# A change to a kernel

A Trainium2 kernel in raw Bass. Each change is traced through the code before it is run; then its result is given, and at the end why.

## The inputs

From the reference program:

~~~python
D_MODEL = 1024
BATCH = 1
SEQ = 256
DEPTH = 1
DEC_BATCH = 8
DEC_SEQ = 4
PAST_LEN = 2048
PAGE_SIZE = 128
A_HEADS = 8
A_HEAD_DIM = 64
A_WIDTH = A_HEADS * A_HEAD_DIM
DILATED = ((128, 1), (512, 4), (2048, 16))
WIN_MAX = max(w for w, _ in DILATED)
QB = 128
POOL_WINDOWS = (2, 4, 8, 16)
POOL_GROUPS = len(POOL_WINDOWS)
B_WIDTH = D_MODEL - A_WIDTH
POOL_GROUP_DIM = B_WIDTH // POOL_GROUPS
POOL_STATE = max(POOL_WINDOWS) - 1
MIX_IN = 3 * A_WIDTH + B_WIDTH
MIX_OUT = A_WIDTH + B_WIDTH
N_MEM = 256
X_HEADS = 4
X_HEAD_DIM = D_MODEL // X_HEADS
X_WIDTH = X_HEADS * X_HEAD_DIM
N_EXPERTS = 32
TOP_K = 4
D_FF = D_MODEL
SWIGLU_LIMIT = 7.0
SWIGLU_ALPHA = 1.702
MOE_BLOCK = 128
N_BUCKETS = 32
REL_MAX_DIST = WIN_MAX
RMS_EPS = 1e-6
NEG = -1e30
kernel_name = 'hybrid_dilated_pool_moe_decode_step'
_drawn_inputs = setup_inputs
def setup_inputs(seed: int = 0) -> dict:
    key = jax.random.key(seed)
    ks = iter(jax.random.split(key, 32))
    def nrm(shape, scale=1.0):
        return jax.random.normal(next(ks), shape, jnp.float32) * scale
    def gain(shape):
        return 1.0 + nrm(shape, 0.05)
    lb = min(WIN_MAX, PAST_LEN)
    return {
        'x_prompt': nrm((BATCH, SEQ, D_MODEL)),
        'x_sample': nrm((DEC_BATCH, DEC_SEQ, D_MODEL)),
        'cache_k_win': nrm((DEPTH, DEC_BATCH, lb, A_HEADS, A_HEAD_DIM)),
        'cache_v_win': nrm((DEPTH, DEC_BATCH, lb, A_HEADS, A_HEAD_DIM)),
        'state_pool': nrm((DEPTH, DEC_BATCH, POOL_STATE, B_WIDTH)),
        'cache_mem_k': nrm((DEPTH, DEC_BATCH, N_MEM, X_HEADS, X_HEAD_DIM)),
        'cache_mem_v': nrm((DEPTH, DEC_BATCH, N_MEM, X_HEADS, X_HEAD_DIM)),
        'mem_prompt': nrm((BATCH, N_MEM, D_MODEL)),
        'rel_bias': nrm((N_BUCKETS, A_HEADS), 0.5),
        'g_mix': gain((DEPTH, D_MODEL)),
        'w_in': nrm((DEPTH, D_MODEL, MIX_IN), D_MODEL ** -0.5),
        'w_pool': nrm((DEPTH, POOL_GROUPS, POOL_GROUP_DIM, POOL_GROUP_DIM), POOL_GROUP_DIM ** -0.5),
        'pool_scale': gain((DEPTH, B_WIDTH)),
        'w_out': nrm((DEPTH, MIX_OUT, D_MODEL), MIX_OUT ** -0.5),
        'g_mem': gain((DEPTH, D_MODEL)),
        'g_x': gain((DEPTH, D_MODEL)),
        'w_xq': nrm((DEPTH, D_MODEL, X_WIDTH), D_MODEL ** -0.5),
        'w_xk': nrm((DEPTH, D_MODEL, X_WIDTH), D_MODEL ** -0.5),
        'w_xv': nrm((DEPTH, D_MODEL, X_WIDTH), D_MODEL ** -0.5),
        'w_xo': nrm((DEPTH, X_WIDTH, D_MODEL), X_WIDTH ** -0.5),
        'g_ff': gain((DEPTH, D_MODEL)),
        'w_router': nrm((DEPTH, D_MODEL, N_EXPERTS), D_MODEL ** -0.5),
        'b_router': nrm((DEPTH, N_EXPERTS), 0.01),
        'w_gate_up': nrm((DEPTH, N_EXPERTS, D_MODEL, 2 * D_FF), D_MODEL ** -0.5),
        'b_gate_up': nrm((DEPTH, N_EXPERTS, 2 * D_FF), 0.01),
        'w_down': nrm((DEPTH, N_EXPERTS, D_FF, D_MODEL), D_FF ** -0.5),
        'b_down': nrm((DEPTH, N_EXPERTS, D_MODEL), 0.01),
        'g_final': gain((D_MODEL,)),
    }
def setup_inputs(seed=0):
    import zlib
    import numpy as np
    out = dict(_drawn_inputs(seed))
    spreads = {}
    factors = {'g_x': 3.142, 'b_gate_up': 8.0, 'b_down': 8.0}
    for name, (base, spread) in spreads.items():
        noise = np.random.default_rng([zlib.crc32(name.encode()), seed]).standard_normal(out[name].shape)
        drawn = base * np.exp(spread * noise) if base else spread * noise
        out[name] = __import__('jax').numpy.asarray(drawn.astype(out[name].dtype))
    for name, factor in factors.items():
        out[name] = (out[name] * factor).astype(out[name].dtype)
    return out
~~~

## The kernel

This version passes the check below. Parts that the changes do not touch are left out, as marked.

~~~python
import math
from contextlib import ExitStack
import concourse.bass as bass
import numpy as np
from concourse import mybir
P = 128
D = 1024
KC = D // P
SEQ, DEC_B, DEC_T = 256, 8, 4
NS = DEC_B * DEC_T
T = SEQ + NS
TOK = [(0, P), (P, P), (SEQ, NS)]
PAST = 2048
HEADS, HD = 8, 64
AW = HEADS * HD
NMEM, XH, XHD = 256, 4, 256
POOLW = (2, 4, 8, 16)
STATE = max(POOLW) - 1
# ... lines 19 to 25 left out
NEG = -1e30
EPS = 1e-6
BUCKETS = 32
TOEP = 384
# ... lines 30 to 45 left out
    toep = bias_rows(dist, np.where(ok, np.log(np.maximum(count, 1)), NEG))
    p = np.arange(P)
    far = 3 * (p // 4) + p % 4
    window = [bias_rows(512 - 4 * p, np.where(p % 4 == 0, math.log(2.0), 0.0)),
              bias_rows(2048 - 16 * far, np.where(p % 4 < 3, 0.0, NEG))]
# ... lines 51 to 53 left out
    fresh = [bias_rows(t - key_t, 0.0) for t in range(DEC_T)]
    kb, kt = np.arange(NS)[:, None] // DEC_T, np.arange(NS)[:, None] % DEC_T
    qb, qt = np.arange(NS)[None, :] // DEC_T, np.arange(NS)[None, :] % DEC_T
# ... lines 57 to 60 left out
    own = ((p[:, None] // 32 == p[:, None] // 8 % 4) & (p[:, None] % 8 == col[None, :] // HD)).astype(np.float32)
    diag = np.concatenate([own, (p[:, None] // 32 == np.arange(DEC_T)[None, :]).astype(np.float32)], 1)
# ... lines 63 to 78 left out
def build(nc, i, o):
    f32, bf16, u32, i32 = mybir.dt.float32, mybir.dt.bfloat16, mybir.dt.uint32, mybir.dt.int32
    ALU, ACT, AX = mybir.AluOpType, mybir.ActivationFunctionType, mybir.AxisListType
    ds = bass.ds
    ctx = ExitStack()
    with ctx:
        def sb(name, shape, dt=f32):
            return ctx.enter_context(nc.sbuf_tensor(name, shape, dt))
        def sem(name):
            return ctx.enter_context(nc.semaphore(name))
        toep_dram = nc.dram_tensor("toep_dram", (P, HEADS, TOEP), f32, kind="Internal").ap()
        wide = sb("wide", [P, KC, 2 * D])
        slim = sb("slim", [P, KC, D])
        x = sb("x", [P, 3, D])
        hn = sb("hn", [P, 3, D])
# ... lines 94 to 99 left out
        ident = sb("ident", [P, P])
# ... lines 101 to 103 left out
        gff = sb("gff", [P, KC])
        small = sb("small", [P, 440])
        eps = sb("eps", [P, 1])
        meansq = sb("meansq", [P, 41])
# ... lines 108 to 116 stand in the diff
        vn = att[:, 3072:4608].rearrange("p (t n) -> p t n", n=AW)
        qkvn = att[:, 0:4608].rearrange("p (c t n) -> p c t n", c=3, n=AW)
        qT = att[:, 4608:5760].rearrange("p (c n) -> p c n", n=T)
        kT = att[:, 5760:6912].rearrange("p (c n) -> p c n", n=T)
        UP = STATE + SEQ
        uP = att[:, 6912:6912 + 4 * UP].rearrange("p (g n) -> p g n", n=UP)
        bias = att[:, 8000:10048].rearrange("p (h n) -> p h n", n=SEQ)
        mvf = mv[:, :, :].rearrange("p t n -> p (t n)")
        dT = mvf[:, 0:1152].rearrange("p (g n) -> p g n", n=T)
# ... lines 126 to 128 left out
        mkTf = mkT[:, :, :].rearrange("p k n -> p (k n)")
        cb = mkTf[0:33, 0:TOEP + 10 * P]
        rb = mkTf[0:33, 1300:1308]
        wr = mkTf[:, 0:256].rearrange("p (k n) -> p k n", n=EXPERTS)
        before = mkTf[:, 256:384]
        rbrep = att[0:33, 4608:5632].rearrange("p (h n) -> p h n", n=P)
        state = scr[0:DEC_B * STATE, 1024:1536]
        wpool = scr[:, 1536:2048].rearrange("p (g n) -> p g n", n=P)
# ... lines 137 to 142 left out
        S_ = [small[:, 128 * s:128 * s + 96].rearrange("p (k t h) -> p k t h", k=3, t=DEC_T) for s in range(2)]
        bs = att[:, 10048:10048 + 64]
        bsw = sb("bsw", [P, 3, DEC_T, HEADS])
        bfr = sb("bfr", [NS, DEC_B, DEC_T, HEADS])
# ... lines 147 to 151 left out
        mx = small[:, 256:288]
        gm = small[:, 288:320]
        zs = small[:, 320:352]
        zz = small[:, 352:384]
# ... lines 156 to 164 stand in the diff
        xown = hn[:, 0:2, :].rearrange("p t n -> p (t n)")[:, 0:D + 16]
        px = att[:, 4096:4352]
        pxT = att[:, 4608:5120].rearrange("p (m b n) -> p m b n", m=2, n=32)
        xkept = [wf[:, 12288 + 1024 * s:13312 + 1024 * s] for s in range(2)]
# ... lines 169 to 202 left out
        TURN = 7
# ... lines 204 to 206 left out
        def add(*name):
            jobs.append(name)
        for t in range(3):
            for h in range(2):
                add("tr1", t, h)
        for c in range(4):
# ... lines 213 to 229 stand in the diff
        add("s", 0, 0), add("s", 0, 1)
        FILL = {(b, lot): [] for b in range(DEC_B) for lot in range(2)}
        for t in range(2):
            for h in range(2):
                FILL[0, t].append(("trm", t, h))
        for n, (t, h) in enumerate([(0, 0), (0, 1), (1, 0), (1, 1)]):
# ... lines 236 to 258 stand in the diff
                add("trck", b, m, 0), add("trck", b, m, 1)
        for t in range(3):
            add("tr2", t, 0), add("tr2", t, 1)
        for c in range(8):
# ... lines 263 to 287 left out
        bank_full = [sem(f"bank_full{b}") for b in range(TURN)]
        bank_free = [sem(f"bank_free{b}") for b in range(TURN)]
        def place(name):
            n = number[name]
            return n % TURN, n // TURN
        def take(pe, *name):
            b, use = place(name)
            if use:
                pe.wait_ge(bank_free[b], use)
            return bank[b], bank_full[b]
        def product(eng, *name):
            b, use = place(name)
            eng.wait_ge(bank_full[b], use + 1)
            return bank[b], bank_free[b]
        def read_out(eng, *name):
            b, use = place(name)
            eng.wait_ge(bank_free[b], use + 1)
        loaded = {}
        def load(eng, name, out, in_):
            eng.dma_start(out, in_).then_inc(loaded[name], 16)
        for n in ("x0", "x1", "x2", "rel", "cbias", "cfresh", "cfirst", "ident", "before", "iota", "gcol", "wr",
                  "state", "wpool", "pscale", "toep", "mem", "expert", "diag", "xdiag", "braw0", "braw1", "braw2", "brow", "bdn",
                  "gfin"):
            loaded[n] = sem(f"loaded_{n}")
# ... lines 312 to 315 left out
        w_read = sem("w_read")
        slim_used = sem("slim_used")
        out_used = sem("out_used")
        k_in = [sem("k_in0"), sem("k_in1")]
        v_in = sem("v_in")
        late_k, late_v = sem("late_k"), sem("late_v")
        ck_in = [sem(f"ck_in{s}") for s in range(4)]
        cv_in = [sem(f"cv_in{s}") for s in range(8)]
        toep_out = sem("toep_out")
        consts = sem("consts")
        squares = sem("squares")
        normed = sem("normed")
        rb_rep = sem("rb_rep")
        pooled = sem("pooled")
        summed = sem("summed")
        expd = sem("expd")
        scaled = sem("scaled")
        scored = sem("scored")
# ... lines 334 to 346 left out
        qrows_in = sem("qrows_in")
        qparts_in = sem("qparts_in")
# ... lines 349 to 353 left out
        stored = {n: sem(f"stored_{n}") for n in ("copies", "kv", "pool", "mk", "mv", "y")}
# ... lines 355 to 371 left out
        KEEP = PAST - DEC_T
# ... lines 373 to 381 left out
        SLIM = ["w_xk", "w_xv", "w_out", "w_xq", "w_xo"]
# ... lines 383 to 386 left out
        def _(sp):
            for t, (t0, n) in enumerate(TOK):
                src = i["x_prompt"][0, t0:t0 + n, :] if t < 2 else i["x_sample"].rearrange("b t d -> (b t) d")
# ... lines 390 to 402 left out
            def copy(n):
                for _ in range(n):
                    dst, src = pieces.pop(0)
                    sp.dma_start(dst, src).then_inc(stored["copies"], 16)
            def slim_round(r):
                if r and r != 3:
                    b, use = place(SLIM_LAST[r - 1])
                    sp.wait_ge(bank_full[b], use + 1)
                src = wch(SLIM[r])
                for n, k in enumerate(LEAVES if r == 3 else range(KC)):
# ... lines 413 to 441 stand in the diff
                    sp.wait_ge(scored, b)
                    window(kwin[(b + 1) % 2], i["cache_k_win"], b + 1, k_in[(b + 1) % 2])
                if b in ROUND_AT:
# ... lines 445 to 448 left out
                sp.wait_ge(bank_full[bb], use + 1)
                window(vwin, i["cache_v_win"], b, v_in)
            copy(COPIES.pop(0))
            sp.wait_ge(scored, DEC_B)
            def cache_mem(dst, name, b, s):
                sp.dma_start(dst, i[name][0, b].rearrange("(p m) h d -> p m (h d)", p=P)).then_inc(s, 16)
# ... lines 455 to 522 left out
            for c, t in enumerate(LAST):
                n = TOK[t][1]
                sp.wait_ge(fin, c + 1)
                dst = o["y_prompt"][0, TOK[t][0]:TOK[t][0] + n, :] if t < 2 else o["y_sample"].rearrange("b t d -> (b t) d")
                sp.dma_start(dst, xout[t][0:n, :]).then_inc(stored["y"], 16)
            sp.wait_ge(stored["y"], 48)
            sp.wait_ge(stored["copies"], 16 * 4 * DEC_B)
        @block.gpsimd
        def _(pool):
            step = [0]
            def link(ins):
                step[0] += 1
                ins.then_inc(pool_done, 1)
                pool.wait_ge(pool_done, step[0])
            nc.gpsimd.memset(ones[:, :], 1.0).then_inc(consts, 1)
            pool.dma_start(o["pool_sample"][0, :, 0:STATE - DEC_T, :], i["state_pool"][0, :, DEC_T:STATE, :]).then_inc(stored["pool"], 16)
            gff_rows = i["g_all"][:, 3, :].rearrange("(b k) a -> a b k", k=KC)
            for a in range(KC):
                pool.dma_start(gff[16 * a:16 * a + 16, :], gff_rows[a], allow_slow_non_contiguous=True).then_inc(gff_in, 16)
            for h in range(HEADS):
                read_out(pool, "toep", h)
# ... lines 544 to 560 stand in the diff
                    if b == 3:
                        for t in range(2):
                            for h in range(2):
                                read_out(pool, "mk", t, h)
                        pool.dma_start(o["mem_k_prompt"][0, 0].rearrange("(p t) h d -> p t (h d)", p=P),
                                       hn[:, 0:2, :]).then_inc(stored["mk"], 16)
# ... lines 567 to 569 left out
            pool.dma_start(o["mem_v_prompt"][0, 0].rearrange("(p t) h d -> p t (h d)", p=P), mv[:, :, :]).then_inc(stored["mv"], 16)
            for s in range(3):
                pool.wait_ge(loaded[f"braw{s}"], 16)
# ... lines 573 to 581 left out
            b_, use = place(("pvxt", 1))
# ... lines 583 to 600 left out
            b_, use = place(("xo", 1, 1))
# ... lines 602 to 615 left out
        def _(act):
            A = nc.scalar.activation
            step = [0]
            def link(ins):
                step[0] += 1
                ins.then_inc(act_done, 1)
                act.wait_ge(act_done, step[0])
            def root(col, n, src, junk, wait_eps=False):
                link(A(junk, src, ACT.Square, accum_out=meansq[0:n, col:col + 1]))
                A(stat[0:n, col:col + 1], meansq[0:n, col:col + 1], ACT.Sqrt, bias=eps[0:n, :], scale=1.0 / D).then_inc(squares, 1)
            act.wait_ge(consts, 2)
            for t, (t0, n) in enumerate(TOK):
                act.wait_ge(loaded[f"x{t}"], 16)
                root(t, n, x[0:n, t, :], hn[0:n, t, :])
            def rows_out(t):
                for c in range(3):
                    ps, s = product(act, "qkv", t, c)
                    A(qkvn[:, c, t, :], ps[:, :], ACT.Copy, scale=HD ** -0.5 if c == 0 else 1.0).then_inc(s, 1)
            for c in range(4):
                ps, s = product(act, "u", c)
                A(uP[:, c, STATE:UP], ps[:, 0:SEQ], ACT.Copy)
                link(A(unew[:, c, :], ps[:, SEQ:T], ACT.Copy))
                A(uS[:, c, :, STATE:US], ps[:, SEQ:T].rearrange("p (b t) -> p b t", t=DEC_T), ACT.Copy).then_inc(s, 1)
# ... lines 639 to 671 stand in the diff
                for h in range(2):
                    A(lg[u % 2][:, h, 0:nk], lg[u % 2][:, h, 0:nk], ACT.Exp, bias=stat[:, 8 + 4 * (u % 2) + h:9 + 4 * (u % 2) + h],
                      accum_out=stat[:, 10 + 4 * (u % 2) + h:11 + 4 * (u % 2) + h]).then_inc(expd, 1)
            def unit_pt(u):
                w = 2 * P * (UNITS[u][1] + 1)
                ps, s = product(act, "pt", u)
                A(pT[u % 2].rearrange("p c n -> p (c n)")[:, 0:w], ps[:, 0:w], ACT.Copy).then_inc(s, 1)
            def unit_out(u):
# ... lines 680 to 688 stand in the diff
                if kind == "trm":
                    for c in range(4):
                        ins = A(ta[:, 4 * h + c, P * t:P * t + P], ps[:, P * c:P * c + P], ACT.Copy,
                                scale=gcol[:, 1, 4 * h + c:4 * h + c + 1])
                    ins.then_inc(s, 1)
                elif kind == "mk":
                    A(hn[:, t, 512 * h:512 * h + 512], ps[:, :], ACT.Copy).then_inc(s, 1)
                elif kind == "trmk":
                    A(mkT[:, 4 * h:4 * h + 4, P * t:P * t + P], ps[:, :].rearrange("p (c n) -> p c n", n=P), ACT.Copy).then_inc(s, 1)
                else:
                    A(mv[:, t, 512 * h:512 * h + 512], ps[:, :], ACT.Copy).then_inc(s, 1)
            def sample_exp(b):
                act.wait_ge(shifted, b + 1)
                A(pr[:, :, :, :], pp[:, :, :, :], ACT.Exp).then_inc(sexp, 1)
            def sample_out(b):
# ... lines 704 to 737 stand in the diff
            act.wait_ge(stored["pool"], 48)
            for t, (t0, n) in enumerate(TOK):
                if t == 1:
# ... lines 741 to 744 left out
            def keys_in(b):
                for m in range(2):
                    ps, s = product(act, "trck", b, m, 0)
                    A(ktm[b % 2][:, 0:4, P * m:P * m + P], ps[:, :].rearrange("p (c n) -> p c n", n=P), ACT.Copy).then_inc(s, 1)
            act.wait_ge(stored["kv"], 64)
# ... lines 750 to 753 left out
            def prompt_exp(u):
# ... lines 755 to 758 left out
                b_, _ = place(("xs", u))
# ... lines 760 to 835 left out
        def _(dve):
            V = nc.vector
            step = [0]
            def link(ins):
                step[0] += 1
                ins.then_inc(dve_done, 1)
                dve.wait_ge(dve_done, step[0])
# ... lines 843 to 851 left out
            def norm(col, n, src, dst, count):
                inverse_root(col, n, count)
                V.tensor_scalar(dst, src, stat[0:n, col:col + 1], None, ALU.mult).then_inc(normed, 1)
# ... lines 855 to 885 left out
            for g, w in enumerate(POOLW):
# ... lines 887 to 900 left out
                dve.sem_inc(pooled, 1)
            dve.wait_ge(qrows_in, 1)
# ... lines 903 to 905 left out
            for c in (1, 2):
                r = slice(NS * c, NS * c + NS)
                link(V.tensor_tensor(qrows[r, :], qrows[r, :], qparts[r, :], ALU.subtract))
# ... lines 909 to 919 stand in the diff
                if u >= 2:
                    b_, use = place(("pt", u - 2))
                    dve.wait_ge(bank_full[b_], use + 1)
                for h in range(2):
                    ps, s = product(dve, "s", u, h)
                    V.tensor_tensor(lg[u % 2][:, h, 0:nk], ps[:, 0:nk], bias[:, 2 * hp + h, SEQ - nk:SEQ], ALU.add).then_inc(s, 1)
                for h in range(2):
                    read_out(dve, "s", u, h)
                    c = 8 + 4 * (u % 2) + h
                    V.tensor_reduce(stat[:, c:c + 1], lg[u % 2][:, h, 0:nk], AX.X, ALU.max, negate=True).then_inc(summed, 1)
            def share(u, n, nk):
                c = 10 + 4 * (u % 2)
# ... lines 932 to 943 stand in the diff
                V.tensor_tensor(pp[:, 0:3, :, :].rearrange("p k t h -> p k (t h)"), s.rearrange("p k t h -> p k (t h)"),
                                gm.unsqueeze(1).broadcast_to([P, 3, 32]), ALU.subtract)
                link(V.tensor_tensor(pp[0:NS, 3, :, :].rearrange("p t h -> p (t h)"), bfr[:, b, :, :].rearrange("p t h -> p (t h)"),
                                     gm[0:NS, :], ALU.subtract))
                dve.sem_inc(shifted, 1)
            def sums(b):
                dve.wait_ge(sexp, b + 1)
                V.tensor_reduce(zs, pr[:, :, :, :].rearrange("p k t h -> p (t h) k"), AX.X, ALU.add).then_inc(zpart, 1)
            def shares(b):
                dve.wait_ge(zall, b + 1)
                link(V.reciprocal(zz, zz))
                V.tensor_tensor(pr[:, :, :, :].rearrange("p k t h -> p k (t h)"), pr[:, :, :, :].rearrange("p k t h -> p k (t h)"),
                                zz.unsqueeze(1).broadcast_to([P, 4, 32]), ALU.mult).then_inc(prob, 1)
            def keep(b):
                if b:
                    b_, use = place(("pvt", b - 1))
                    dve.wait_ge(bank_full[b_], use + 1)
                else:
# ... lines 962 to 990 stand in the diff
                dve.wait_ge(bank_full[b_], use + 1)
            link(V.memset(qm, 0.0))
            def residual(name, t, halves=(0, 1)):
                if t < 2:
                    n = P
                    for h in halves:
                        ps, s = product(dve, name, t, h)
                        dst = x[0:n, t, 512 * h:512 * h + 512]
                        V.tensor_tensor(dst, dst, ps[0:n, :], ALU.add).then_inc(s, 1)
                    return
                ps, s = product(dve, name, 2)
                for part in range(2):
                    for h in range(2):
                        dst = x[0:NS, 2, 512 * h:512 * h + 512]
# ... lines 1005 to 1025 left out
            def xmax(u):
                if u >= 2:
                    b_, use = place(("xpt", u - 2))
# ... lines 1029 to 1193 left out
        def _(pe):
# ... lines 1195 to 1234 left out
            ins.then_inc(s, 1)
            pe.wait_ge(loaded["state"], 16)
            ps, s = take(pe, "state")
            ns = DEC_B * STATE
# ... lines 1239 to 1252 stand in the diff
            for c in range(4):
                ins = TR(ps[0:STATE, P * c:P * c + P], uP[:, c, UP - STATE:UP], ident[:, :])
            ins.then_inc(s, 1)
            ps, s = take(pe, "uts")
# ... lines 1257 to 1262 stand in the diff
                    ins = M(tk[c][0][:, :], ta[:, k, P:2 * P], wide[:, k, 512 * c:512 * c + 512], start=k == 0, stop=k == KC - 1)
                    if k == KC - 1:
# ... lines 1265 to 1288 stand in the diff
                for h in range(2):
                    ps, s = take(pe, "s", u, h)
                    r = slice(64 * h, 64 * h + 64)
                    M(ps[:, 0:nk], qT[r, hp, P * qt:P * qt + P], kT[r, hp, 0:nk], start=True, stop=True).then_inc(s, 1)
# ... lines 1293 to 1295 left out
            def turned(u):
                hp, qt = UNITS[u]
                pe.wait_ge(scaled, u + 1)
                ps, s = take(pe, "pt", u)
                for h in range(2):
                    for c in range(qt + 1):
                        z = P * ((qt + 1) * h + c)
                        ins = TR(ps[:, z:z + P], lg[u % 2][:, h, P * c:P * c + P], ident[:, :])
                ins.then_inc(s, 1)
            def unit_values(u):
                hp, qt = UNITS[u]
                read_out(pe, "pt", u)
                ps, s = take(pe, "o", u)
                for h in range(2):
                    for c in range(qt + 1):
                        hd = 64 * (2 * hp + h)
                        ins = M(ps[64 * h:64 * h + 64, 0:P], vn[:, c, hd:hd + 64], pT[u % 2][:, (qt + 1) * h + c, :], start=c == 0, stop=c == qt)
                ins.then_inc(s, 1)
# ... lines 1314 to 1362 left out
            def values(b):
                pe.wait_ge(prob, b + 1)
                pe.wait_ge(v_in, 64 * (b + 1))
                pe.wait_ge(late_v, b + 1)
                ps, s = take(pe, "pv", b)
                flat = pr[:, :, :, :].rearrange("p k t h -> p k (t h)")
                for k, kind in enumerate((2, 0, 1, 3)):
                    for t in range(DEC_T):
                        g = slice(32 * t, 32 * t + 32)
                        if kind == 3:
                            ins = M(ps[g, :], flat[0:NS, 3, :], vn[0:NS, 2, :], start=False, stop=True, tile_position=(0, 32 * t))
                        else:
                            ins = M(ps[g, :], flat[:, kind, :], vwin[:, 8 if kind == 2 else 4 * kind + t, :], start=k == 0, stop=False)
                ins.then_inc(s, 1)
            def turn_values(b):
                read_out(pe, "pv", b)
                ps, s = take(pe, "pvt", b)
# ... lines 1380 to 1409 stand in the diff
            values(DEC_B - 1)
            rows_times("out", 1, tb, P, P)
            turn_values(DEC_B - 1)
# ... lines 1413 to 1685 left out
    ins = {n: nc.dram_tensor(f"in_{n}", a.shape, _mybir.dt.from_np(a.dtype), kind="ExternalInput").ap() for n, a in arrays.items()}
# ... lines 1687 to 1690 left out
~~~

## The check

Each version is built for the chip and then run in the instruction-level simulator with its race detector on. The run must end, and the outputs must be finite and agree with the reference within bounds. A version can fail by a data race, a semaphore race, a deadlock, NaN or inf, wrong values, a read of memory that it has not written, or a refusal by the build. The simulator fills memory that was never written with NaN and refuses most reads of bytes that still belong to an earlier tile.

## Change 1, to the kernel above

~~~diff
--- before.py
+++ after.py
@@ -108,9 +108,13 @@
         idx = sb("idx", [P, 3, 8], u32)
         most = sb("most", [1, 1], i32)
         wf = wide[:, :, :].rearrange("p k n -> p (k n)")
+        slimf = slim[:, :, :].rearrange("p k n -> p (k n)")
         kwin = [wf[:, 4608 * s:4608 * s + 4608].rearrange("p (s n) -> p s n", n=AW) for s in range(2)]
+        kfirst = slimf[:, 3584:8192].rearrange("p (s n) -> p s n", n=AW)
         vwin = wf[:, 9216:13824].rearrange("p (s n) -> p s n", n=AW)
         prod = wf[:, 13824:15360].rearrange("p (s n) -> p s n", n=AW)
+        prod_first = slimf[:, 512:2048].rearrange("p (s n) -> p s n", n=AW)
+        pool_rows = slimf[0:NS, 2048:3072]
         cmem = [wf[:, 2048 * s:2048 * s + 2048].rearrange("p (m n) -> p m n", n=D) for s in range(8)]
         qn = att[:, 0:1536].rearrange("p (t n) -> p t n", n=AW)
         kn = att[:, 1536:3072].rearrange("p (t n) -> p t n", n=AW)
@@ -156,9 +160,9 @@
         stat = small[:, 384:440]
         own = hn[:, 2, 0:AW + DEC_T]
         kept = wf[:, 15360:15872]
-        qrows = wf[0:96, 13824:14336]
-        qparts = wf[0:96, 15872:16128].bitcast(bf16)
-        rowsel = wf[0:96, 16128:16144].bitcast(bf16)
+        qrows = slimf[0:96, 0:512]
+        qparts = hn[0:96, 2, 516:772].bitcast(bf16)
+        rowsel = hn[0:96, 2, 772:788].bitcast(bf16)
         ktm = [att[:, 2048 * s:2048 * s + 2048].rearrange("p (k n) -> p k n", n=NMEM) for s in range(2)]
         QB = DEC_B * (NS + DEC_T)
         qm = att[:, 4608:4608 + KC * QB]
@@ -213,17 +217,17 @@
             add("u", c)
         for c in range(3):
             add("qkv", 0, c)
-        add("bias_w"), add("bias_f"), add("state")
+        add("bias_w"), add("bias_f"), add("state"), add("qkv", 2)
         for h in range(HEADS):
             add("toep", h)
-        add("qkv", 2), add("utp"), add("uts")
+        add("utp"), add("uts"), add("trq", 2), add("trk", 2), add("fresh", 0), add("fresh", 1), add("trq", 0), add("trk", 0)
+        for g in range(4):
+            add("pool", g)
         for c in range(3):
             add("qkv", 1, c)
-        for t in range(3):
-            add("trq", t), add("trk", t)
-        add("fresh", 0), add("fresh", 1)
-        for g in range(4):
-            add("pool", g)
+        for t in range(DEC_T):
+            add("qb", 0, t)
+        add("trq", 1), add("trk", 1)
         COPIES = [8, 1, 1, 1, 1, 2, 1, 2, 2, 2, 3, 2, 1, 3]
         ROUND_AT = {3: 1, 7: 2}
         UNITS = [(hp, qt) for hp in range(4) for qt in range(2)]
@@ -236,23 +240,24 @@
             FILL[1 + n // 2, n % 2].append(("mk", t, h))
             FILL[3, n // 2].append(("trmk", t, h))
             FILL[3 + n, 1].append(("mv", t, h))
-        add("qb", 0, 0), add("qb", 0, 1)
-        for b in range(DEC_B):
-            add("qb", b, 2), add("pt", b)
+        add("qb", 1, 0), add("qb", 1, 1)
+        for lot in range(2):
+            for f in FILL[0, lot]:
+                add(*f)
+        for b in range(1, DEC_B):
+            add("qb", b, 2), add("pt", b - 1)
             if b >= 2:
                 add("pvt", b - 2)
             for f in FILL[b, 0]:
                 add(*f)
-            add("qb", b, 3), add("o", b)
-            if b + 1 < DEC_B:
-                add("s", b + 1, 0), add("s", b + 1, 1)
+            add("qb", b, 3), add("o", b - 1), add("s", b, 0), add("s", b, 1)
             if b + 1 < DEC_B:
                 add("qb", b + 1, 0), add("qb", b + 1, 1)
-            if b:
-                add("pv", b - 1)
+            add("pv", b - 1)
             for f in FILL[b, 1]:
                 add(*f)
-        add("pvt", DEC_B - 2), add("out", 0, 0), add("out", 0, 1), add("pv", DEC_B - 1)
+        add("pt", DEC_B - 1)
+        add("pvt", DEC_B - 2), add("o", DEC_B - 1), add("out", 0, 0), add("out", 0, 1), add("pv", DEC_B - 1)
         add("out", 1, 0), add("out", 1, 1), add("pvt", DEC_B - 1), add("out", 2)
         for b in range(2):
             for m in range(2):
@@ -413,29 +418,29 @@
                     if r == 3:
                         sp.wait_ge(out_used, n // 2 + 1)
                     sp.dma_start(slim[:, k, :], src[k]).then_inc(slim_in[k], 16)
-            b, use = place(("tr1", 2, 1))
-            sp.wait_ge(bank_full[b], use + 1)
-            load(sp, "mem", hn[:, 0:2, :], i["mem_prompt"][0].rearrange("(p t) d -> p t d", p=P))
-            copy(COPIES.pop(0))
-            sp.wait_ge(toep_out, 32)
-            skew = bass.AP(toep_dram.tensor, P - 1, [[HEADS * TOEP - 1, P], [TOEP, HEADS], [1, SEQ]])
-            load(sp, "toep", bias, skew)
-            copy(COPIES.pop(0))
             def window(dst, cache, b, s):
                 src = cache[0, b]
                 sp.dma_start(dst[:, 0:4, :], src[PAST - 512:PAST].rearrange("(p t) h d -> p t (h d)", p=P)).then_inc(s, 16)
                 far = src.rearrange("(p t) h d -> p t (h d)", p=P)[0:96, 0:4, :].rearrange("(g r) t n -> r g t n", r=3)
                 for r in range(3):
                     sp.dma_start(dst[r:P:4, 4:8, :], far[r]).then_inc(s, 16)
-            sp.wait_ge(w_read, 3)
-            window(kwin[0], i["cache_k_win"], 0, k_in[0])
+            window(kfirst, i["cache_k_win"], 0, k_in[0])
+            b, use = place(("tr1", 2, 1))
+            sp.wait_ge(bank_full[b], use + 1)
+            load(sp, "mem", hn[:, 0:2, :], i["mem_prompt"][0].rearrange("(p t) d -> p t d", p=P))
+            load(sp, "diag", own, i["c_diag"])
+            copy(COPIES.pop(0))
+            sp.wait_ge(toep_out, 32)
+            skew = bass.AP(toep_dram.tensor, P - 1, [[HEADS * TOEP - 1, P], [TOEP, HEADS], [1, SEQ]])
+            load(sp, "toep", bias, skew)
+            copy(COPIES.pop(0))
             sp.wait_ge(w_read, 5)
             window(kwin[1], i["cache_k_win"], 1, k_in[1])
             sp.wait_ge(w_read, 7)
             window(vwin, i["cache_v_win"], 0, v_in)
+            sp.wait_ge(stored["pool"], 48)
+            sp.wait_ge(scored, 1)
             slim_round(0)
-            sp.wait_ge(stored["pool"], 48)
-            load(sp, "diag", own, i["c_diag"])
             copy(COPIES.pop(0))
             for b in range(1, DEC_B):
                 if b + 1 < DEC_B:
@@ -544,17 +549,18 @@
             pool.dma_start(toep_dram[:, 0:5, :], toep_sb[0]).then_inc(toep_out, 16)
             pool.dma_start(toep_dram[:, 5:8, :], toep_sb[1]).then_inc(toep_out, 16)
             read_out(pool, "utp")
-            pool.dma_start(o["pool_prompt"][0, 0], hn[0:STATE, 2, 0:512]).then_inc(stored["pool"], 16)
+            pool.dma_start(o["pool_prompt"][0, 0], pool_rows[0:STATE, 0:512]).then_inc(stored["pool"], 16)
             read_out(pool, "uts")
-            pool.dma_start(o["pool_sample"][0, :, STATE - DEC_T:STATE, :], hn[0:NS, 2, 512:1024]).then_inc(stored["pool"], 16)
-            for c, (kp, ks) in ((1, ("k_win_prompt", "k_win_sample")), (2, ("v_win_prompt", "v_win_sample"))):
-                read_out(pool, "qkv", 0, c), read_out(pool, "qkv", 1, c), read_out(pool, "qkv", 2)
-                pool.dma_start(o[kp][0, 0].rearrange("(t p) h d -> p t (h d)", p=P), qkvn[:, c, 0:2, :]).then_inc(stored["kv"], 16)
-                pool.dma_start(o[ks][0, :, KEEP:PAST].rearrange("b t h d -> b t (h d)"),
-                               qkvn[0:NS, c, 2, :]).then_inc(stored["kv"], 16)
+            pool.dma_start(o["pool_sample"][0, :, STATE - DEC_T:STATE, :], pool_rows[:, 512:1024]).then_inc(stored["pool"], 16)
             for b in range(DEC_B):
                 pool.wait_ge(scored, b + 1)
                 nc.gpsimd.partition_all_reduce(gm, mx, P, bass.bass_isa.ReduceOp.max).then_inc(gmax, 1)
+                if b == 0:
+                    for c, (kp, ks) in ((1, ("k_win_prompt", "k_win_sample")), (2, ("v_win_prompt", "v_win_sample"))):
+                        read_out(pool, "qkv", 0, c), read_out(pool, "qkv", 1, c), read_out(pool, "qkv", 2)
+                        pool.dma_start(o[kp][0, 0].rearrange("(t p) h d -> p t (h d)", p=P), qkvn[:, c, 0:2, :]).then_inc(stored["kv"], 16)
+                        pool.dma_start(o[ks][0, :, KEEP:PAST].rearrange("b t h d -> b t (h d)"),
+                                       qkvn[0:NS, c, 2, :]).then_inc(stored["kv"], 16)
                 pool.wait_ge(zpart, b + 1)
                 nc.gpsimd.partition_all_reduce(zz, zs, P, bass.bass_isa.ReduceOp.add).then_inc(zall, 1)
                 if b in (3, 4):
@@ -639,33 +645,47 @@
             rows_out(0)
             ps, s = product(act, "state")
             A(uS[:, :, :, 0:STATE], ps[:, 0:480].rearrange("p (g b n) -> p g b n", g=4, n=STATE), ACT.Copy).then_inc(s, 1)
+            def late_rows(win, done):
+                for s in range(4):
+                    ins = A(win[32 * s:32 * s + 32, 8, :], win[96:128, s, :], ACT.Copy)
+                ins.then_inc(done, 1)
+            def late_keys(b):
+                act.wait_ge(k_in[b % 2], 64 * (b // 2 + 1))
+                late_rows(kwin[b % 2] if b else kfirst, late_k)
+            def late_values(b):
+                act.wait_ge(v_in, 64 * (b + 1))
+                late_rows(vwin, late_v)
+            def turned_in(t):
+                t0, n = TOK[t]
+                for name, dst in (("trq", qT), ("trk", kT)):
+                    ps, s = product(act, name, t)
+                    A(dst[:, :, t0:t0 + n], ps[:, :].rearrange("p (c n) -> p c n", n=P)[:, :, 0:n], ACT.Copy).then_inc(s, 1)
+            late_keys(0)
+            ps, s = product(act, "qkv", 2)
+            for c in range(3):
+                ins = A(qrows[NS * c:NS * c + NS, :], ps[0:NS, :], ACT.Copy, scale=HD ** -0.5)
+            ins.then_inc(qrows_in, 1)
+            for c in range(3):
+                ins = A(qkvn[0:NS, c, 2, :], ps[NS * c:NS * c + NS, :], ACT.Copy, scale=HD ** -0.5 if c == 0 else 1.0)
+            ins.then_inc(s, 1)
             for h in range(HEADS):
                 ps, s = product(act, "toep", h)
                 A(toep_sb[h // 5][:, h % 5, :], ps[:, 0:TOEP], ACT.Copy).then_inc(s, 1)
-            ps, s = product(act, "qkv", 2)
-            for c in range(3):
-                ins = A(qkvn[0:NS, c, 2, :], ps[NS * c:NS * c + NS, :], ACT.Copy, scale=HD ** -0.5 if c == 0 else 1.0)
-            ins.then_inc(s, 1)
             ps, s = product(act, "utp")
-            A(hn[0:STATE, 2, 0:512], ps[0:STATE, :], ACT.Copy).then_inc(s, 1)
+            A(pool_rows[0:STATE, 0:512], ps[0:STATE, :], ACT.Copy).then_inc(s, 1)
             ps, s = product(act, "uts")
-            A(hn[0:NS, 2, 512:1024], ps[0:NS, :], ACT.Copy).then_inc(s, 1)
-            read_out(act, "qkv", 2)
-            b_, use = place(("qkv", 1, 2))
-            act.wait_ge(bank_full[b_], use + 1)
-            for c in range(3):
-                ins = A(qrows[NS * c:NS * c + NS, :], qn[0:NS, 2, :], ACT.Copy)
-            ins.then_inc(qrows_in, 1)
-            rows_out(1)
-            for t, (t0, n) in enumerate(TOK):
-                for name, dst in (("trq", qT), ("trk", kT)):
-                    ps, s = product(act, name, t)
-                    A(dst[:, :, t0:t0 + n], ps[:, :].rearrange("p (c n) -> p c n", n=P)[:, :, 0:n], ACT.Copy).then_inc(s, 1)
+            A(pool_rows[:, 512:1024], ps[0:NS, :], ACT.Copy).then_inc(s, 1)
+            turned_in(2), turned_in(0)
             act.wait_ge(loaded["pscale"], 16)
-            act.wait_ge(toep_out, 32)
             for g in range(4):
                 ps, s = product(act, "pool", g)
                 A(tb[:, 4 + g, :], ps[:, 0:T], ACT.Copy, scale=pscale[:, g:g + 1]).then_inc(s, 1)
+            act.wait_ge(loaded["mem"], 16)
+            for t in range(2):
+                root(3 + t, P, hn[:, t, :], mkTf[:, 0:D] if t == 0 else mkTf[:, D:2 * D])
+            rows_out(1)
+            turned_in(1)
+            act.wait_ge(toep_out, 32)
             def unit_exp(u):
                 nk = P * (UNITS[u][1] + 1)
                 act.wait_ge(summed, 2 * u + 2)
@@ -680,9 +700,6 @@
                 hp, qt = UNITS[u]
                 ps, s = product(act, "o", u)
                 A(tb[:, hp, P * qt:P * qt + P], ps[:, 0:P], ACT.Copy).then_inc(s, 1)
-            act.wait_ge(loaded["mem"], 16)
-            for t in range(2):
-                root(3 + t, P, hn[:, t, :], mkTf[:, 0:D] if t == 0 else mkTf[:, D:2 * D])
             def fill(name):
                 kind, t, h = name
                 ps, s = product(act, *name)
@@ -704,34 +721,28 @@
                 ps, s = product(act, "pvt", b)
                 c0 = SEQ + DEC_T * b
                 A(tb[:, 0:4, c0:c0 + DEC_T], ps[:, 0:16].rearrange("p (c t) -> p c t", t=DEC_T), ACT.Copy).then_inc(s, 1)
-            def late_rows(win, done):
-                for s in range(4):
-                    ins = A(win[32 * s:32 * s + 32, 8, :], win[96:128, s, :], ACT.Copy)
-                ins.then_inc(done, 1)
-            def late_keys(b):
-                act.wait_ge(k_in[b % 2], 64 * (b // 2 + 1))
-                late_rows(kwin[b % 2], late_k)
-            def late_values(b):
-                act.wait_ge(v_in, 64 * (b + 1))
-                late_rows(vwin, late_v)
             unit_exp(0)
-            late_keys(0)
-            for b in range(DEC_B):
-                unit_pt(b)
+            late_keys(1)
+            for lot in range(2):
+                for f in FILL[0, lot]:
+                    fill(f)
+            for b in range(1, DEC_B):
+                unit_pt(b - 1)
                 if b >= 2:
                     sample_out(b - 2)
-                if b:
-                    sample_exp(b - 1)
-                    late_values(b - 1)
+                sample_exp(b - 1)
+                late_values(b - 1)
                 for f in FILL[b, 0]:
                     fill(f)
-                unit_out(b)
+                unit_out(b - 1)
+                unit_exp(b)
                 if b + 1 < DEC_B:
-                    unit_exp(b + 1)
                     late_keys(b + 1)
                 for f in FILL[b, 1]:
                     fill(f)
+            unit_pt(DEC_B - 1)
             sample_out(DEC_B - 2)
+            unit_out(DEC_B - 1)
             late_values(DEC_B - 1)
             sample_exp(DEC_B - 1)
             act.wait_ge(stored["mk"], 16)
@@ -909,11 +920,6 @@
                 link(V.tensor_copy(qparts[r, :], qrows[r, :]))
             link(V.tensor_tensor(qrows[64:96, :], qrows[64:96, :], qparts[64:96, :], ALU.subtract))
             V.tensor_copy(qparts[64:96, :], qrows[64:96, :]).then_inc(qparts_in, 1)
-            for h in range(2):
-                ps, s = product(dve, "fresh", h)
-                dst = bfr[:, :, :, :].rearrange("p b t (c h) -> p h c (b t)", h=2)[:, h]
-                V.tensor_tensor(dst, dst, ps[0:NS, 0:128].rearrange("p (c q) -> p c q", q=NS), ALU.add).then_inc(s, 1)
-            dve.wait_ge(loaded["toep"], 16)
             def logits(u):
                 hp, qt = UNITS[u]
                 nk = P * (qt + 1)
@@ -932,12 +938,6 @@
                 link(V.reciprocal(stat[:, c:c + 2], stat[:, c:c + 2]))
                 V.tensor_tensor(lg[u % 2][:, :, 0:nk], lg[u % 2][:, :, 0:nk],
                                 stat[:, c:c + 2].unsqueeze(2).broadcast_to([P, 2, nk]), ALU.mult).then_inc(scaled, 1)
-            for g in range(4):
-                b_, use = place(("pool", g))
-                dve.wait_ge(bank_full[b_], use + 1)
-            logits(0)
-            for t in range(2):
-                norm(3 + t, P, hn[:, t, :], hn[:, t, :], 4 + t)
             def shift(b):
                 dve.wait_ge(gmax, b + 1)
                 s = S_[b % 2]
@@ -962,29 +962,52 @@
                     dve.wait_ge(loaded["diag"], 16)
                 ps, s = product(dve, "pv", b)
                 V.tensor_tensor(kept, ps[:, :], own[:, 0:AW], ALU.mult).then_inc(s, 1)
-            for b in range(DEC_B):
-                dve.wait_ge(expd, 2 * b + 2)
-                share(b, b + 1, P * (UNITS[b][1] + 1))
-                dve.wait_ge(k_in[b % 2], 64 * (b // 2 + 1))
-                dve.wait_ge(late_k, b + 1)
-                kw = kwin[b % 2]
-                for t in range(DEC_T):
-                    ps, s = product(dve, "qb", b, t)
-                    pair = kw[:, 0:8, :].rearrange("p (k s) n -> p k s n", k=2)[:, :, t, :]
-                    V.tensor_tensor(prod[:, 0:2, :], pair, ps[:, :].unsqueeze(1).broadcast_to([P, 2, AW]), ALU.mult)
-                    V.tensor_tensor(prod[:, 2, :], kw[:, 8, :], ps[:, :], ALU.mult).then_inc(s, 1)
-                    read_out(dve, "qb", b, t)
-                    link(V.tensor_reduce(S_[b % 2][:, :, t, :], prod.rearrange("p k (h d) -> p k h d", d=HD), AX.X, ALU.add))
-                    if b and t < 3:
-                        (shift, sums, shares)[t](b - 1)
-                    if b >= 2 and t == 0:
-                        keep(b - 2)
-                    if t == 2 and b + 1 < DEC_B:
-                        logits(b + 1)
+            def row(b, t):
+                kw, pd = (kwin[b % 2], prod) if b else (kfirst, prod_first)
+                ps, s = product(dve, "qb", b, t)
+                pair = kw[:, 0:8, :].rearrange("p (k s) n -> p k s n", k=2)[:, :, t, :]
+                V.tensor_tensor(pd[:, 0:2, :], pair, ps[:, :].unsqueeze(1).broadcast_to([P, 2, AW]), ALU.mult)
+                V.tensor_tensor(pd[:, 2, :], kw[:, 8, :], ps[:, :], ALU.mult).then_inc(s, 1)
+                read_out(dve, "qb", b, t)
+                link(V.tensor_reduce(S_[b % 2][:, :, t, :], pd.rearrange("p k (h d) -> p k h d", d=HD), AX.X, ALU.add))
+            def largest_score(b):
                 s = S_[b % 2]
                 link(V.tensor_tensor(s, s, bsw[:, :, :, :], ALU.add))
                 link(V.tensor_reduce(mx, s.rearrange("p k t h -> p (t h) k"), AX.X, ALU.max))
                 V.tensor_tensor(mx[0:NS, :], mx[0:NS, :], bfr[:, b, :, :].rearrange("p t h -> p (t h)"), ALU.max).then_inc(scored, 1)
+            dve.wait_ge(k_in[0], 64)
+            dve.wait_ge(late_k, 1)
+            for t in range(DEC_T):
+                row(0, t)
+            for h in range(2):
+                ps, s = product(dve, "fresh", h)
+                dst = bfr[:, :, :, :].rearrange("p b t (c h) -> p h c (b t)", h=2)[:, h]
+                V.tensor_tensor(dst, dst, ps[0:NS, 0:128].rearrange("p (c q) -> p c q", q=NS), ALU.add).then_inc(s, 1)
+            link(V.memset(stat[:, 55:56], 0.0))
+            largest_score(0)
+            for t in range(2):
+                norm(3 + t, P, hn[:, t, :], hn[:, t, :], 4 + t)
+            dve.wait_ge(loaded["toep"], 16)
+            for g in range(4):
+                b_, use = place(("pool", g))
+                dve.wait_ge(bank_full[b_], use + 1)
+            logits(0)
+            for b in range(1, DEC_B):
+                dve.wait_ge(expd, 2 * b)
+                share(b - 1, b, P * (UNITS[b - 1][1] + 1))
+                dve.wait_ge(k_in[b % 2], 64 * (b // 2 + 1))
+                dve.wait_ge(late_k, b + 1)
+                for t in range(DEC_T):
+                    row(b, t)
+                    if t < 3:
+                        (shift, sums, shares)[t](b - 1)
+                    if b >= 2 and t == 0:
+                        keep(b - 2)
+                    if t == 2:
+                        logits(b)
+                largest_score(b)
+            dve.wait_ge(expd, 2 * DEC_B)
+            share(DEC_B - 1, DEC_B, P * (UNITS[DEC_B - 1][1] + 1))
             shift(DEC_B - 1), keep(DEC_B - 2), sums(DEC_B - 1), shares(DEC_B - 1)
             for u in range(2):
                 b_, use = place(("s", DEC_B - 1, u))
@@ -1239,14 +1262,14 @@
             for c in range(4):
                 ins = TR(ps[:, ns * c:ns * c + ns], state[:, P * c:P * c + P], ident[0:ns, 0:ns])
             ins.then_inc(s, 1)
-            for h in range(HEADS):
-                ps, s = take(pe, "toep", h)
-                M(ps[:, 0:TOEP], rbrep[:, h, :], cb[:, 0:TOEP], start=True, stop=True).then_inc(s, 1)
             ps, s = take(pe, "qkv", 2)
             for k in range(KC):
                 for c in range(3):
                     ins = M(ps[NS * c:NS * c + NS, :], ta[:, k, SEQ:T], wide[:, k, 512 * c:512 * c + 512], start=k == 0, stop=k == KC - 1)
             ins.then_inc(s, 1)
+            for h in range(HEADS):
+                ps, s = take(pe, "toep", h)
+                M(ps[:, 0:TOEP], rbrep[:, h, :], cb[:, 0:TOEP], start=True, stop=True).then_inc(s, 1)
             for c in range(4):
                 read_out(pe, "u", c)
             ps, s = take(pe, "utp")
@@ -1257,6 +1280,32 @@
             for c in range(4):
                 ins = TR(ps[0:NS, P * c:P * c + P], unew[:, c, :], ident[:, :])
             ins.then_inc(s, 1)
+            def turn_rows(t):
+                t0, n = TOK[t]
+                for ci, name, src in ((0, "trq", qn), (1, "trk", kn)):
+                    read_out(pe, *(("qkv", t, ci) if t < 2 else ("qkv", 2)))
+                    ps, s = take(pe, name, t)
+                    for c in range(4):
+                        ins = TR(ps[:, P * c:P * c + n], src[0:n, t, P * c:P * c + P], ident[0:n, 0:n])
+                    ins.then_inc(s, 1)
+            turn_rows(2)
+            read_out(pe, "trq", 2), read_out(pe, "trk", 2)
+            for h in range(2):
+                ps, s = take(pe, "fresh", h)
+                for c in range(4):
+                    ins = M(ps[0:NS, NS * c:NS * c + NS], kT[64 * h:64 * h + 64, c, SEQ:T], qT[64 * h:64 * h + 64, c, SEQ:T], start=True, stop=True)
+                ins.then_inc(s, 1)
+            turn_rows(0)
+            pe.wait_ge(loaded["wpool"], 16)
+            for g in range(4):
+                pe.wait_ge(pooled, g + 1)
+                ps, s = take(pe, "pool", g)
+                M(ps[:, 0:T], wpool[:, g, :], dT[:, g, :], start=True, stop=True).then_inc(s, 1)
+            def row(b, t):
+                ps, s = take(pe, "qb", b, t)
+                r = DEC_T * b + t
+                M(ps[:, :], rowsel[:, r:r + 1].broadcast_to([96, P]), qparts, start=True, stop=True).then_inc(s, 1)
+            ROWS_AT = {1: (0, 1), 3: (2,), 4: (3,)}
             tk = [take(pe, "qkv", 1, c) for c in range(3)]
             for k in range(KC):
                 for c in range(3):
@@ -1265,24 +1314,10 @@
                         ins.then_inc(tk[c][1], 1)
                 if k < KC - 1:
                     ins.then_inc(w_read, 1)
-            for t, (t0, n) in enumerate(TOK):
-                for ci, name, src in ((0, "trq", qn), (1, "trk", kn)):
-                    read_out(pe, *(("qkv", t, ci) if t < 2 else ("qkv", 2)))
-                    ps, s = take(pe, name, t)
-                    for c in range(4):
-                        ins = TR(ps[:, P * c:P * c + n], src[0:n, t, P * c:P * c + P], ident[0:n, 0:n])
-                    ins.then_inc(s, 1)
-            for h in range(2):
-                read_out(pe, "trq", 2), read_out(pe, "trk", 2)
-                ps, s = take(pe, "fresh", h)
-                for c in range(4):
-                    ins = M(ps[0:NS, NS * c:NS * c + NS], kT[64 * h:64 * h + 64, c, SEQ:T], qT[64 * h:64 * h + 64, c, SEQ:T], start=True, stop=True)
-                ins.then_inc(s, 1)
-            pe.wait_ge(loaded["wpool"], 16)
-            for g in range(4):
-                pe.wait_ge(pooled, g + 1)
-                ps, s = take(pe, "pool", g)
-                M(ps[:, 0:T], wpool[:, g, :], dT[:, g, :], start=True, stop=True).then_inc(s, 1)
+                for t in ROWS_AT.get(k, ()):
+                    pe.wait_ge(qparts_in, 1)
+                    row(0, t)
+            turn_rows(1)
             def scores(u):
                 hp, qt = UNITS[u]
                 nk = P * (qt + 1)
@@ -1380,30 +1415,28 @@
                 for c in range(4):
                     ins = M(ps[:, 4 * c:4 * c + 4], kept[:, P * c:P * c + P], own[:, AW:AW + DEC_T], start=True, stop=True)
                 ins.then_inc(s, 1)
-            def row(b, t):
-                ps, s = take(pe, "qb", b, t)
-                r = DEC_T * b + t
-                M(ps[:, :], rowsel[:, r:r + 1].broadcast_to([96, P]), qparts, start=True, stop=True).then_inc(s, 1)
-            pe.wait_ge(qparts_in, 1)
-            row(0, 0), row(0, 1)
-            for b in range(DEC_B):
+            row(1, 0), row(1, 1)
+            for lot in range(2):
+                for f in FILL[0, lot]:
+                    fill(f)
+            for b in range(1, DEC_B):
                 row(b, 2)
-                turned(b)
+                turned(b - 1)
                 if b >= 2:
                     turn_values(b - 2)
                 for f in FILL[b, 0]:
                     fill(f)
                 row(b, 3)
-                unit_values(b)
-                if b + 1 < DEC_B:
-                    scores(b + 1)
+                unit_values(b - 1)
+                scores(b)
                 if b + 1 < DEC_B:
                     row(b + 1, 0), row(b + 1, 1)
-                if b:
-                    values(b - 1)
+                values(b - 1)
                 for f in FILL[b, 1]:
                     fill(f)
+            turned(DEC_B - 1)
             turn_values(DEC_B - 2)
+            unit_values(DEC_B - 1)
             round_[0] = 3
             read_out(pe, "o", DEC_B - 1)
             rows_times("out", 0, tb, P, 0)
~~~

### Trace

1. Hunks in order.
- Views: `kfirst`, `prod_first`, `pool_rows` and `qrows` go into `slim`; `qparts` and `rowsel` go into `hn` row 2.
- Job list: `qkv 2` moves ahead of `toep`; `fresh` and `pool` move ahead of `qkv 1`; `qb 0 t` moves up. The unit jobs run one trip later.
- SP: the first key window goes to `kfirst` with no wait. `diag` is loaded earlier. `slim_round(0)` now waits for `stored["pool"]` 48 and `scored` 1.
- Pool queue: pool rows are stored from `slim`; the kv stores move after the first all-reduce.
- ScalarE: `late_keys(0)` and `qkv 2` come early, `turned_in` is split, and the `toep_out` wait moves later.
- VectorE: `fresh` moves after four `row(0, t)`. `logits(0)` and the norms follow. The main loop starts at 1.
- TensorE: the same reordering as the job list, with rows placed inside the `qkv 1` loop.

2. Views in `slim`. `qrows` holds 0:512, `prod_first` 512:2048, `pool_rows` 2048:3072 and `kfirst` 3584:8192. They are disjoint and end exactly at KC*D = 8192. In `hn` row 2, `own` holds 0:516, `qparts` 516:772 (256 words are 512 bf16) and `rowsel` 772:788 (32 bf16). These are disjoint as well. The writer of `rowsel` is in left-out lines, so its ordering cannot be read here.

3. Reuse of `slim` by `slim_round(0)`. The SP waits for the three pool stores (3*16 = 48) and for `scored` 1. `scored` comes after every `row(0, t)` and after the reads of `qrows` that make `qparts`. The overwrite is ordered behind the last readers.

4. Does `window(kfirst, ...)` write all that `row` reads? `dst[:, 0:4, :]` covers every partition, but `dst[r:P:4, 4:8, :]` for r = 0, 1, 2 leaves partitions 3, 7, ..., 127 unwritten in slots 4 to 7. `late_rows` writes slot 8 only. `row(0, t)` reads `kw[:, 0:8, :]` on all 128 partitions. The earlier `kwin[0]` lay in `wide`, over weight columns that were already loaded. `kfirst` slots 4 to 7 are `slim` columns 5632:7680, and no printed line writes them on those partitions before `slim_round(0)`. A bias of NEG does not excuse a read of memory that was never written, so this is a fault if the rows run. Whether a left-out line fills `slim` is not shown.

5. PSUM slots by job number. `place` gives `n % TURN` with TURN = 7, and `take` waits for `bank_free[b]` to reach `use`. Counting onwards from `trq 2` as offset 0:
- `trq 2` 0, `trk 2` 1, `fresh 0` 2, `fresh 1` 3, `trq 0` 4, `trk 0` 5;
- `pool 0` 6, `pool 1` 7, `pool 2` 8, `pool 3` 9;
- `qkv 1` 10 to 12, `qb 0 0` to `qb 0 3` 13 to 16, `trq 1` 17, `trk 1` 18.

The TensorE code takes them in this same order: `turn_rows(2)`, the `fresh` loop, `turn_rows(0)`, the `pool` loop, the `tk` list, the rows at k = 1, 3 and 4, then `turn_rows(1)`. The job order itself agrees with the engine.

6. Who must release each bank before TensorE gets to the first row?
- `pool 0` at 6 follows `uts` at -1, which ScalarE frees.
- `pool 1` at 7 follows `trq 2` at 0, freed by `turned_in(2)`.
- `pool 2` at 8 follows `trk 2` at 1, freed the same way.
- `pool 3` at 9 follows `fresh 0` at 2, since 9 - 2 = 7.
- `qkv 1 0` at 10 follows `fresh 1` at 3.

So `take(pe, "pool", 3)` waits for the release of `fresh 0`, and the `tk` list waits for that of `fresh 1`.

7. When is `fresh 0` released? Its only reader is VectorE's `V.tensor_tensor(dst, dst, ps[0:NS, 0:128]...).then_inc(s, 1)`. The old copy, which stood ahead of `logits`, is removed. The new copy stands after `for t in range(DEC_T): row(0, t)`. The first of those rows executes `product(dve, "qb", 0, t)`, which waits for `bank_full` of `qb 0 0`.

8. When does `qb 0 0` fill? TensorE's `row(0, 0)` runs under `ROWS_AT = {1: (0, 1), ...}` inside the `qkv 1` loop. That loop follows the `pool` loop and the three `tk` takes in program order. Waits sit on the engine's own instruction stream, so a row cannot be issued past an earlier unmet wait. The reordering that the Trainium skill's TensorE page allows is the pulling ahead of weight loads only, with matmuls in program order.

The cycle is then:
- TensorE holds at `pool 3` for VectorE's release of `fresh 0`;
- VectorE holds at `row(0, 0)` for TensorE's `qb 0 0`;
- `qb 0 0` stands behind `pool 3`.

9. Can another increment satisfy that `bank_free` wait? The count asked for is `use`, the number of earlier products in that bank. Each printed reader adds one for its product, and no later product in the bank can exist before `pool 3` is taken. The full count therefore needs `fresh 0`. The building of `number` is left out, but a list index is what `place` implies, and the printed order matches the take order. Taking `pool` with bank distance 7 does not depend on where the sequence starts.

10. Would the old order have closed it? Previously `fresh` was read directly after `qparts`, ahead of any `qb` product, so `pool 2` and `pool 3` gained their banks. The change puts four dependent rows in between.

11. Other places. `act.wait_ge(toep_out, 32)` formerly preceded the `tb[:, 4 + g, :]` writes and now follows them. Where `toep_sb` lives is left out, so a race there is only possible. `late_k` is counted in order: 1 from `kfirst`, then `late_keys(1)` gives 2, which `row(1, ...)` needs. `expd` at `2 * b` with `share(b - 1, ...)` matches two increments per unit. The kv stores after the first all-reduce are not reached.

12. Ranking. The unwritten key slots of step 4 would be refused as a read of memory that was never written, but their first read is in `row(0, 0)` on VectorE, which never gets its product. The cycle of steps 6 to 8 is met first and holds on every schedule. The possible race on `toep_sb` rests on unseen lines. The forecast is that the run stops with TensorE at `pool 3` and VectorE at `qb 0 0`.

Verdict before the run: it deadlocks (chance of passing: 3 in 100).

### Result

The version deadlocked.

~~~text
DeadlockException: Deadlock detected!
simulate(): machine quiescent with 25 timeline(s) still parked — deadlock:
  core 0 I-1373: parked on SemWait { wait: SyncWait { sync_type: semaphore, id: 105, ant_name: Some("bank_full5"), wait_mode: sem_ge_imm, wait_value: Some(6), wait_reg: None }, receive_overhead_ns: 7 }
  core 0 I-3403: parked on SemWait { wait: SyncWait { sync_type: semaphore, id: 108, ant_name: Some("bank_free1"), wait_mode: sem_ge_imm, wait_value: Some(5), wait_reg: None }, receive_overhead_ns: 29 }
  core 0 I-457: parked on SemWait { wait: SyncWait { sync_type: semaphore, id: 187, ant_name: Some("scored"), wait_mode: sem_ge_imm, wait_value: Some(1), wait_reg: None }, receive_overhead_ns: 35 }
  core 0 I-670: parked on SemWait { wait: SyncWait { sync_type: semaphore, id: 101, ant_name: Some("bank_full1"), wait_mode: sem_ge_imm, wait_value: Some(6), wait_reg: None }, receive_overhead_ns: 8 }
[cut]
~~~

## Trying a fix

Steps 6 to 8 found it: I-3403, `bank_free1` 5, is TensorE at `pool 3`, job 36; I-1373, `bank_full5` 6, is VectorE at `qb 0 0`, job 40. The list is cut. Reading `fresh` first breaks the cycle; step 4's unwritten key slots also need finite rows.

~~~diff
--- before.py
+++ after.py
@@ -426,4 +426,5 @@
                     sp.dma_start(dst[r:P:4, 4:8, :], far[r]).then_inc(s, 16)
             window(kfirst, i["cache_k_win"], 0, k_in[0])
+            sp.dma_start(kfirst[3:P:4, 4:8, :], i["cache_k_win"][0, 0, 0:P].rearrange("(p t) h d -> p t (h d)", t=4)).then_inc(k_in[0], 16)
             b, use = place(("tr1", 2, 1))
             sp.wait_ge(bank_full[b], use + 1)
@@ -651,5 +652,5 @@
                 ins.then_inc(done, 1)
             def late_keys(b):
-                act.wait_ge(k_in[b % 2], 64 * (b // 2 + 1))
+                act.wait_ge(k_in[b % 2], 64 * (b // 2 + 1) + 16 * (1 - b % 2))
                 late_rows(kwin[b % 2] if b else kfirst, late_k)
             def late_values(b):
@@ -976,12 +977,12 @@
                 link(V.tensor_reduce(mx, s.rearrange("p k t h -> p (t h) k"), AX.X, ALU.max))
                 V.tensor_tensor(mx[0:NS, :], mx[0:NS, :], bfr[:, b, :, :].rearrange("p t h -> p (t h)"), ALU.max).then_inc(scored, 1)
-            dve.wait_ge(k_in[0], 64)
-            dve.wait_ge(late_k, 1)
-            for t in range(DEC_T):
-                row(0, t)
             for h in range(2):
                 ps, s = product(dve, "fresh", h)
                 dst = bfr[:, :, :, :].rearrange("p b t (c h) -> p h c (b t)", h=2)[:, h]
                 V.tensor_tensor(dst, dst, ps[0:NS, 0:128].rearrange("p (c q) -> p c q", q=NS), ALU.add).then_inc(s, 1)
+            dve.wait_ge(k_in[0], 80)
+            dve.wait_ge(late_k, 1)
+            for t in range(DEC_T):
+                row(0, t)
             link(V.memset(stat[:, 55:56], 0.0))
             largest_score(0)
@@ -996,5 +997,5 @@
                 dve.wait_ge(expd, 2 * b)
                 share(b - 1, b, P * (UNITS[b - 1][1] + 1))
-                dve.wait_ge(k_in[b % 2], 64 * (b // 2 + 1))
+                dve.wait_ge(k_in[b % 2], 64 * (b // 2 + 1) + 16 * (1 - b % 2))
                 dve.wait_ge(late_k, b + 1)
                 for t in range(DEC_T):
~~~

`fresh 0` and `fresh 1` now free their banks without any `qb` product, so `pool 3` and `qkv 1 0` can be taken. The fifth DMA gives the masked key slots finite values and raises every even `k_in` count by 16; a left-out wait on it would be a risk. The later `toep_out` wait may still hide a race with the `tb` writes, depending on where `toep_sb` lies. Passing is somewhat likelier than not. Chance of passing: 56 in 100.

The patched version passed the check.

The run confirms that the patched order ends without a deadlock, race or wrong value; it was not run on a chip. The patch cures the fault and keeps the rest of the change: TensorE issues `fresh` before `qb 0 0` anyway, so reading it first gives up no early row. The fill of `kfirst` was not tested alone, and a left-out line may write those slots, so its need is not proven. The doubt about `toep_sb` and a left-out `k_in` wait were guesses at left-out lines; neither showed a fault.

## Why change 1 failed

The rule comes from the code: product n uses bank n % 7, and `take` waits until `bank_free` reaches n // 7. The reader of the product seven places earlier must therefore not wait first for anything that TensorE issues after that `take`. In the first kernel VectorE read `fresh` before any `qb` product.

A chip would hang too: the cycle lies in the kernel's own waits, and the Trainium skill's page on debugging hangs lists unsatisfiable semaphore waits as a cause.

The trace in hindsight. The forecast was right, by the right cause; steps 6 to 8 decided it.

Step 10 is false in "so `pool 2` and `pool 3` gained their banks". In the old list, counting from `trq 0` as 0, `fresh 0` and `fresh 1` were 6 and 7, and pool 2 and pool 3 were 10 and 11, reusing the banks of `trk 1` (3) and `trq 2` (4). The banks of `fresh` went to `s 0 1` (13) and `qb 0 0` (14).

Step 4's second fault was not reached by a run of its own: the failing version stopped before any row, and the patched version fills those slots by a fifth DMA. Step 9 rested on the left-out `number`, which the message bears out. The doubts over `rowsel` and `toep_sb` rested on left-out lines; the patched version shows no simulator fault there.

To carry over. When products in a rotating set of PSUM banks are reordered, find for each `take` the product one full turn earlier (seven places here) and check that its reader's engine does not first wait, directly or through another engine, for anything that TensorE issues after that `take`. When a buffer moves, check that whatever its loads skip and a later instruction reads is still written before that read.
